# A change to a kernel

A Trainium2 kernel in raw Bass. Each change is traced through the code before it is run; then its result is given, and at the end why.

## The inputs

From the reference program:

~~~python
D_MODEL = 1024
BATCH = 1
SEQ = 512
DEPTH = 1
D_POOL = D_MODEL
POOL_GROUPS = 4
POOL_GROUP_DIM = D_POOL // POOL_GROUPS
POOL_WINDOWS = (2, 4, 8, 16)
D_MLSTM = D_MODEL
MLSTM_HEADS = 4
HEAD_DIM = D_MLSTM // MLSTM_HEADS
N_DIRS = 2
CONV_WIDTH = 5
CHUNK = 128
N_BRANCHES = 2
EPS = 1e-6
NEG_INIT = -1e30
SPLIT_SIZES = (D_POOL, D_POOL, D_MLSTM, D_MLSTM, D_MLSTM, D_MLSTM, D_MLSTM,
               2 * N_DIRS * MLSTM_HEADS, D_MODEL, D_MODEL)
D_IN = 2 * D_POOL + 5 * D_MLSTM + 2 * N_DIRS * MLSTM_HEADS + N_BRANCHES * D_MODEL
DEPTH_2 = 2
HEAD_DIM_2 = 64
A_Q_HEADS = 6
A_KV_HEADS = 2
WINDOW = 128
B_HEADS = 6
MOBA_BLOCK = 256
MOBA_TOPK = 3
MOBA_Q_CHUNK = 64
C_HEADS = 12
FOX_Q_BLOCK = 128
MEM_HEADS = 4
MEM_LEN = 256
EVEN_MIX = (A_Q_HEADS + B_HEADS + MEM_HEADS) * HEAD_DIM_2
ODD_MIX = (C_HEADS + MEM_HEADS) * HEAD_DIM_2
EVEN_IN = sum(EVEN_SPLIT)
ODD_IN = sum(ODD_SPLIT)
N_ALIBI = A_Q_HEADS + B_HEADS
NEG = -1e30
SCALE = HEAD_DIM_2 ** -0.5
def setup_inputs(seed=0):
    out = dict(first_inputs(seed))
    for name, value in second_inputs(seed + 1).items():
        if name != "x":
            out[name + "_2"] = value
    return out
def setup_inputs(seed=0):
    import zlib
    import numpy as np
    out = dict(_drawn_inputs(seed))
    spreads = {}
    factors = {'conv_qk_b': 8.0,
     'b_igate': 8.0,
     'e_norm_2': 8.0,
     'e_qk_norm_2': 8.0,
     'e_sinks_2': 5.937,
     'e_mem_norm_2': 8.0,
     'o_norm_2': 8.0,
     'o_qk_norm_2': 8.0,
     'o_mem_norm_2': 8.0}
    for name, (base, spread) in spreads.items():
        noise = np.random.default_rng([zlib.crc32(name.encode()), seed]).standard_normal(out[name].shape)
        drawn = base * np.exp(spread * noise) if base else spread * noise
        out[name] = __import__('jax').numpy.asarray(drawn.astype(out[name].dtype))
    for name, factor in factors.items():
        out[name] = (out[name] * factor).astype(out[name].dtype)
    return out
~~~

## The kernel

This version passes the check below. Parts that the changes do not touch are left out, as marked.

~~~python
from collections import namedtuple
from contextlib import ExitStack
import numpy as np
import concourse.bass as bass
from concourse import mybir
F32 = mybir.dt.float32
F32R = mybir.dt.float32r
BF16 = mybir.dt.bfloat16
ACT = mybir.ActivationFunctionType
ALU = mybir.AluOpType
AX = mybir.AxisListType
P = 128
D = 1024
KT = D // P
# ... lines 15 to 22 left out
FLOOR = -3e38
# ... lines 24 to 27 left out
UW = S + 2 * PAD
CW = S + TAPS - 1
VW = HD + 2
PROB_AT = {(0, 0): 0, (1, 0): 512, (0, 1): 640, (1, 1): 1024, (0, 2): 1280, (1, 2): 1536, (0, 3): 1920, (1, 3): 2048}
# ... lines 32 to 37 left out
MEM = 256
MT = MEM // P
# ... lines 40 to 45 left out
VC = {}
# ... lines 47 to 70 left out
def edge_constants():
    out = []
    for w in WINDOWS:
        for t0 in (0, S - PAD):
            for t in range(t0, t0 + PAD):
                lo, hi = max(t - w // 2, 0), min(t + w - 1 - w // 2, S - 1)
# ... lines 77 to 87 left out
        self.eng, self.sem, self.n = eng, sem, 0
# ... lines 89 to 92 left out
def hybrid_block_then_two_attention_layers(nc, A, vecs_d, consts_d, out):
    stack = ExitStack()
    with stack:
        base = (nc.sbuf_base + 63) // 64 * 64
        K = 1024
        def at(name, shape, offset, dt=F32):
            return nc.alloc_sbuf_tensor_at(name, shape, dt, offset=base + offset)
        def sem(name):
            return stack.enter_context(nc.semaphore(name))
        HT, OP, RAW, WHI, R0, R1, R2, R3, R4, CST = (
# ... lines 103 to 149 left out
        prob = at("prob", [P, PROB], OP)
        prob_lo = at("prob_lo", [P, PROB], OP, F32R)
        prob_mid = at("prob_mid_hi", [P, S], OP + 13 * K, F32R)
        prob_hi = [[at(f"prob_first_hi{h}", [P, 2 * S], first, F32R), prob_mid,
                    at(f"prob_last_hi{h}", [P, 2 * S], last, F32R)] for h, (first, last) in enumerate(places)]
        hrow = at("hrow", [P, TT, HD], OP + 16 * K)
        hfwd = at("hfwd", [P, 2, HD], OP + 10 * K)
        hsq = at("hsq", [P, HD], OP + 12 * K)
        gbT = at("gbT", [P, KT, S], R2)
        orow1 = at("orow1", [P, TT, D], R0)
        xagain = at("xagain", [P, TT, D], R1)
        gpost = at("gpost", [P, D], R2)
        junk = at("junk", [P, TT, S], R2 + 4 * K)
        memrow = at("memrow", [P, MT, D], R3)
        memn = at("memn", [P, MT, D], R3 + 8 * K)
        memT = [(at(f"memT_hi{i}", [P, KT, MEM], place, F32R), at(f"memT_lo{i}", [P, KT, MEM], place + 8 * K, F32R))
                for i, place in enumerate((OP, R1))]
        hn_sq, hn_rs, hn_hi, hn_lo = ([at(f"{n}{L}", [P, 2, S], place + 4 * i * K, dt) for L, place in enumerate((R3, OP + 16 * K))]
# ... lines 168 to 175 left out
        for name, ntile, vcols, voff in (("e", 12, 512, 24 * K), ("o", 14, 768, 28 * K)):
            LAYERS.append((at("qk_" + name, [P, ntile, S], R1), at("v_" + name, [P, TT, vcols], R1 + voff)))
        op_raw = at("op_raw", [P, KT, S], OP + 16 * K)
        half_sums = [(at(f"half_sum{n}_hi", [P, 4, UC], HT + 8 * n * K, F32R), at(f"half_sum{n}_lo", [P, 4, UC], HT + (8 * n + 4) * K, F32R))
                     for n in range(3)]
        sum_raw = at("sum_raw", [P, 4, UC], R0 + 12 * K)
        sum_less = [at("sum_less_e", [P, 4, UC], R1 + 16 * K), at("sum_less_o", [P, 4, UC], R1 + 20 * K)]
        w_keep = [at("w_keep_e", [P, SLOT], R3), at("w_keep_o", [P, SLOT], R1 + 12 * K)]
# ... lines 184 to 195 stand in the diff
        aux = stack.enter_context(nc.psum_tensor("aux", [P, 4, S], F32))
        def V(name, j=0, n=1):
            return vecs[:, VC[name] + j:VC[name] + j + n]
# ... lines 199 to 223 left out
        tr_hi = sem("tr_hi")
        tr_lo = sem("tr_lo")
# ... lines 226 to 259 left out
        zb_ready = sem("zb_ready")
        post_in = sem("post_in")
        post_ssq = sem("post_ssq")
# ... lines 263 to 268 stand in the diff
        ln_done = sem("ln_done")
        rs_ready = sem("rs_ready")
        hn_done = sem("hn_done")
# ... lines 272 to 301 left out
        y_read = sem("y_banks_read")
        s3_ready = sem("s3_by_pool")
        sum_ready = sem("half_sums_by_vector")
# ... lines 305 to 321 left out
        SEVEN = (0, 1)
        OUT = {L: plan["eo"[L] + "_out"] for L in SEVEN}
# ... lines 324 to 327 left out
        A11_B11, S3_T3, A12_B21, S2_T2, S1_T1, S4_B22, A22_T4 = range(7)
# ... lines 329 to 343 left out
        def wait_unit_done(eng, n):
            if n in OUT_UNITS:
# ... lines 346 to 348 left out
                else:
                    eng.wait_ge(acc_ready, 2 * (OUT[SEVEN[stage_]][1] + u - 4))
# ... lines 351 to 370 left out
        def wait_split(eng, n):
            if n in STAGED:
                eng.wait_ge(term_w_split, LATE * OUT_UNITS[n][0] + OUT_UNITS[n][1] - 2)
                return
            eng.wait_ge(w_split_pool if n in BY_POOL else w_split, splits(n))
# ... lines 376 to 383 left out
        def piece(d, j):
            lo, hi = (P * j, S) if d == 0 else (0, P * (j + 1))
            return lo, hi, slice(PROB_AT[d, j], PROB_AT[d, j] + hi - lo)
        def tr_bank(k):
            return aux[:, k % 4, :]
# ... lines 389 to 422 left out
        for L, q0 in enumerate((10, 12)):
# ... lines 424 to 431 left out
        NP = len(PAIRS[0])
        NQ = NP // 2
# ... lines 434 to 447 left out
        for L in range(2):
# ... lines 449 to 483 left out
        def _(sp):
# ... lines 485 to 591 left out
            stage("e_mem", wview(A["e_w_mem_kv_2"][0]), 0)
            n = plan["e_qk"][0]
            AQ, AK, AV, BQ, BK, BV, MQ, Z = E_COLS
            tiles = [(AQ + HD2 * j, AQ + HD2 * (j + 3)) for j in range(3)] + [AK]
# ... lines 596 to 601 stand in the diff
                for c, w, col in ((0, P, AV), (P, 3 * P, BV)):
                    sp.dma_start(raw4[:, n % SLOTS, :, c:c + w],
                                 E_IN[:, 4 * u:4 * u + 4, col:col + w]).then_inc(w_loaded[n % SLOTS], 16)
# ... lines 605 to 616 left out
            def stage_sevenfold(L, view):
                n, before, at_ = OUT[L][0], L * NP, SEVEN.index(L)
# ... lines 619 to 638 left out
                sp.wait_ge(acc_ready, 2 * (plan["eo"[L] + "_z"][1] + 4))
                stored_term(T2, w_late[:, :], late_in)
                sp.wait_ge(prT_ready, before + NP)
# ... lines 642 to 647 stand in the diff
            narrow(plan["o_f"][0], O_IN, CF, C_HEADS)
            n = plan["o_qk"][0]
            for u in range(6):
# ... lines 651 to 658 left out
            def spread(h):
                if h >= 3:
                    last = max(i for i, job in enumerate(JOBS[1]) if job.bias is not None and job.bias[1] == h - 3)
# ... lines 662 to 672 left out
            at_ = SEVEN.index(1)
            def store(rows, col):
                sp.dma_start(outv[:, rows, col:col + WIDE], xrow[:, rows, col:col + WIDE]).then_inc(stored, 16)
            sp.wait_ge(y_read, 2 * at_ + 2)
            store(slice(0, 2), 0)
            sp.wait_ge(z_read, 2 * at_ + 2)
# ... lines 679 to 687 left out
        def _(pool):
# ... lines 689 to 706 left out
            def split_narrow(n, width, groups):
# ... lines 708 to 714 left out
                hi = whi[:, slot, 0:KT * P].rearrange("p (k c) -> p k c", k=KT)
                lo = wlo[:, slot, 0:KT * P].rearrange("p (k c) -> p k c", k=KT)
# ... lines 717 to 725 left out
            for b in range(len(BATCHES)):
# ... lines 727 to 731 left out
                nc.gpsimd.tensor_tensor(b21, b21, b22, ALU.subtract).then_inc(terms_made, 1)
            for u in range(4):
                split(plan["e_z"][0] + u)
            def third_sum(L):
                for k in range(4):
# ... lines 737 to 740 left out
                    nc.gpsimd.tensor_tensor(op_lo[:, k, late], op_raw[:, k, late], op_hi[:, k, late].bitcast(F32),
                                            ALU.subtract).then_inc(s3_ready, 1)
            def out_weights(L):
# ... lines 744 to 747 left out
                wait_unit_done(pool, n + A12_B21 - SLOTS)
# ... lines 749 to 759 left out
            nc.gpsimd.tensor_tensor(both[:, :, 32:32 + C_HEADS], src, both[:, :, 0:C_HEADS].bitcast(F32),
                                    ALU.subtract).then_inc(w_split_pool, 1)
# ... lines 762 to 767 left out
        def _(act):
# ... lines 769 to 772 left out
            def weight_heads(upto):
                while seen["unit"] <= min(upto, UNITS - 1):
# ... lines 775 to 780 left out
                    if n in IN_HALVES:
                        nc.scalar.activation(whi[:, slot, 0:SLOT // 2], raw[:, slot, 0:SLOT // 2], ACT.Copy).then_inc(w_hi_half, 1)
# ... lines 783 to 785 left out
                    else:
                        nc.scalar.activation(whi[:, slot, :], raw[:, slot, :], ACT.Copy).then_inc(w_hi, 1)
            def weight_head_second_half(n):
                slot = n % SLOTS
                nc.scalar.activation(whi[:, slot, SLOT // 2:SLOT], raw[:, slot, SLOT // 2:SLOT], ACT.Copy).then_inc(w_hi, 1)
            def squares(src, dst, tiles, col, wait):
                for t in range(tiles):
                    wait(t)
                    square(src, dst, t, col)
                    root(col + t)
# ... lines 796 to 799 left out
            def root(c):
                act.wait_ge(rssq_ready, seen["rssq"])
                nc.scalar.activation(small[:, c:c + 1], small[:, c:c + 1], ACT.Sqrt, scale=1.0 / D,
                                     bias=small[:, 14:15]).then_inc(rsd_ready, 1)
            def heads_of_transposes(gain, dst, cols, bank=tr_bank, tiles=range(KT)):
                for k in tiles:
                    seen["tr"] += 1
# ... lines 807 to 812 stand in the diff
                nc.scalar.activation(dst, src, ACT.Copy).then_inc(hi_ready, 1)
            def evac(a, s, half, dst, func, **kw):
                act.wait_ge(acc_ready, a * 2 + 1 + half)
# ... lines 816 to 818 left out
            def stage(name, dst, func, bias=None):
                n0, a0, units = plan[name]
                act.wait_ge(acc_free, a0)
                for u in range(units):
                    for half in range(2):
                        j = u * 2 + half
                        kw = {} if bias is None else {"bias": V(bias[0], j + bias[1])}
# ... lines 826 to 835 left out
            heads_of_transposes("pre_g", ht_hi, S, first_bank)
            weight_heads(2)
            def softplus_of_minus_abs(src, tmp):
                step(nc.scalar.activation(tmp, src, ACT.Abs))
                step(nc.scalar.activation(tmp, tmp, ACT.Exp, scale=-1.0))
# ... lines 841 to 843 left out
            for u in range(units):
                for half in range(2):
                    evac(a0 + u, (a0 + u) % 2, half, uT[:, 2 * u + half:2 * u + half + 1, PAD:PAD + S], ACT.Copy)
# ... lines 847 to 865 left out
            for d in range(2):
                nc.scalar.activation(floorc[:, :, d, :], gmT[:, :, 1, d, 0:HEADS], ACT.Exp, scale=-1.0).then_inc(floor_ready, 1)
# ... lines 868 to 876 left out
            def qk_silu(u):
                for half in range(2):
                    j = u * 2 + half
                    act.wait_ge(conv_ready, j + 1)
                    nc.scalar.activation(qkT[:, j:j + 1, :], cacc[:, j % 4:j % 4 + 1, :], ACT.Silu,
                                         bias=V("conv_b", j)).then_inc(silu_ready, 1)
# ... lines 883 to 906 left out
            def heads_of_qk(h):
                for part, tiles in enumerate(heads_tiles(h)):
                    nc.scalar.activation(qk_hi[h][part][:], qkT[:, tiles, :], ACT.Copy).then_inc(qk_hi_ready, 1)
            def heads_of_probabilities(h):
                act.wait_ge(p_ready, TT * (h + 1))
                for c, (lo, hi) in enumerate(CHUNKS):
                    nc.scalar.activation(prob_hi[h][c][:], prob[:, lo:hi], ACT.Copy).then_inc(prob_hi_ready, 1)
# ... lines 914 to 919 left out
            def decays():
                for j in range(TT):
                    for d in range(2):
# ... lines 923 to 926 left out
                        nc.scalar.activation(tile, tile, ACT.Exp, scale=-1.0).then_inc(d_ready, 1)
# ... lines 928 to 930 left out
            for h in range(HEADS):
# ... lines 932 to 942 left out
                for t in range(TT):
# ... lines 944 to 951 left out
                    nc.scalar.activation(hfwd[:, t % 2, :], aux[:, b, 0:HD], ACT.Copy,
                                         scale=small[:, 16 + 2 * (t % 2):17 + 2 * (t % 2)]).then_inc(hf_ready, 1)
# ... lines 954 to 956 left out
                nc.scalar.activation(small[:, 8:12], small[:, 4:8], ACT.Exp, scale=-0.5).then_inc(hrs_ready, 1)
# ... lines 958 to 970 left out
            memv = A["mem_2"][0].rearrange("(t p) d -> p t d", p=P)
            act.dma_start(memrow[:], memv).then_inc(mem_in, 16)
            act.dma_start(masks2[:], consts_d[:, 2 * P + 2 * S:]).then_inc(masks2_in, 16)
            stage("gb", gbT, ACT.Sigmoid, ("b_merge", KT))
            squares(memrow, memn, MT, 20, lambda t: act.wait_ge(mem_in, 16))
# ... lines 976 to 981 left out
            act.dma_start(gpost[:], A["norm_post_g"][0:1, :].to_broadcast([P, D])).then_inc(post_in, 16)
# ... lines 983 to 991 left out
                square(xrow, xnrow, t, 0)
                root(t)
# ... lines 994 to 1002 stand in the diff
                act.wait_ge(post_ssq, TT + t + 1)
                nc.scalar.activation(small[:, 4 + t:5 + t], stats[:, 5, 2 * t + 1:2 * t + 2], ACT.Sqrt, scale=1.0 / D,
# ... lines 1005 to 1016 left out
            def head_norm_rsqrt(cols):
                n0 = seen["hn"]
                for n in (n0, n0 + 1):
# ... lines 1020 to 1022 left out
                    nc.scalar.activation(hn_rs[L][:, n % 2, 0:cols], aux[:, n % 2, 0:cols], ACT.Ln, scale=1.0 / HD2,
                                         bias=small[:, 14:15]).then_inc(ln_done, 1)
                for n in (n0, n0 + 1):
                    act.wait_ge(ln_done, n + 1)
                    nc.scalar.activation(hn_rs[L][:, n % 2, 0:cols], hn_rs[L][:, n % 2, 0:cols], ACT.Exp, scale=-0.5).then_inc(rs_ready, 1)
                seen["hn"] += 2
            def value_rows(a, dst, tiles, u):
                act.wait_ge(acc_free, a)
                for half in range(2):
                    act.wait_ge(acc_ready, 2 * a + 1 + half)
                    src = acc[:, 2 * (a % 2) + half, :]
                    if tiles == TT:
                        ins = nc.scalar.activation(dst[:, 2 * half:2 * half + 2, UC * u:UC * u + UC],
                                                   src.rearrange("p (t c) -> p t c", t=2), ACT.Copy)
# ... lines 1037 to 1041 left out
            for L, name in enumerate("eo"):
                qk, vv = LAYERS[L]
                hn_base = seen["hn"]
                def heads_of_parts(parts):
                    for part in parts:
                        hi, whole, _ = split_operand(L, part)
                        act.wait_ge(hn_done, hn_base + part.tile + (1 if part.kind == "m" else 3))
                        nc.scalar.activation(hi, whole, ACT.Copy).then_inc(part_hi_ready, 1)
# ... lines 1050 to 1092 left out
                def half_of_z(hu):
# ... lines 1094 to 1096 left out
                    nc.scalar.activation(zT[:, hu % 2, :], z_bank, ACT.Tanh, scale=0.5).then_inc(th_ready, 1)
                def probabilities_of(p):
                    if pairs[p][0].sink is not None:
# ... lines 1100 to 1103 left out
                        at_ = VC["sinks"] + pairs[p][0].sink
                        nc.scalar.activation(pr[:, pr_slot(p, 0):pr_slot(p, 0) + 2, pairs[p][0].keys],
                                             vecs[:, at_:at_ + A_HEADS // 2 + 1:A_HEADS // 2], ACT.Copy).then_inc(sink_ready, 1)
                    for e, job in enumerate(pairs[p]):
                        i = 2 * p + e
                        act.wait_ge(nm_ready, 2 * pairs_done + i + 1)
                        if e == 0 and job.sink is not None:
                            act.wait_ge(sink_ready, p + 1)
                        tile = pr[:, pr_slot(p, e), 0:job.keys + (job.sink is not None)]
                        if job.bias is None and pairs_done + p >= 3:
                            act.wait_ge(prT_ready, pairs_done + p - 2)
                        nc.scalar.activation(tile, tile if job.bias is not None else logit_bank(L, p, e)[:, 0:job.keys], ACT.Exp,
                                             scale=-1.0, bias=stats[:, 1, i:i + 1],
                                             accum_out=stats[:, 2, i:i + 1]).then_inc(pr_ready, 1)
                def normalised(p):
                    act.wait_ge(ri_ready, pairs_done + p + 1)
                    for e, job in enumerate(pairs[p]):
                        tile = pr[:, pr_slot(p, e), 0:job.keys]
                        nc.scalar.activation(tile, tile, ACT.Copy,
                                             scale=stats[:, 4, 2 * p + e:2 * p + e + 1]).then_inc(norm_ready, 1)
                def staged_weight_head(u):
                    n, at_ = OUT[L][0], SEVEN.index(L)
                    slot = (n + u) % SLOTS
                    wait_unit_done(act, n + u - SLOTS)
                    source, landed, count = {S2_T2: (w_late, late_in, 16 * at_ + 16),
                                             S1_T1: (w_again[L], again_in, 16 * at_ + 16),
                                             S4_B22: (w_mixed, mixed_in, 32 * at_ + 32),
                                             A22_T4: (w_keep[L], keep_in, 48 * at_ + 48)}[u]
                    act.wait_ge(landed, count)
                    nc.scalar.activation(whi[:, slot, :], source[:], ACT.Copy).then_inc(term_w_hi, 1)
                def half_sum_head(m, ks=slice(0, 4), sums=0):
                    act.wait_ge(sum_ready, 3 * SEVEN.index(L) + sums)
# ... lines 1136 to 1143 stand in the diff
                        normalised(2 * i - 1)
                    if i < NQ:
                        probabilities_of(2 * i)
                    if out_due(i) is not None:
# ... lines 1148 to 1152 left out
                    if i < NQ:
                        normalised(2 * i)
                        probabilities_of(2 * i + 1)
                pairs_done += NP
                half_sum_head(0, slice(3, 4), 2)
                half_sum_head(1, sums=2)
# ... lines 1159 to 1172 stand in the diff
            seen = {"rssq": 0, "rsd": 0, "tr": 0, "t": 0, "lo": 0, "hn": 0, "arg": 0, "unit": 0}
            v = nc.vector
            def weight_rests(upto):
                while seen["unit"] <= min(upto, UNITS - 1):
# ... lines 1177 to 1181 left out
                    if n in IN_HALVES:
                        dve.wait_ge(w_hi_half, IN_HALVES.index(n) + 1)
                        half = slice(0, SLOT // 2)
                        v.tensor_tensor(wlo[:, slot, half], raw[:, slot, half], whi[:, slot, half].bitcast(F32),
                                        ALU.subtract).then_inc(w_split_half, 1)
# ... lines 1187 to 1191 left out
                    v.tensor_tensor(wlo[:, slot, :], raw[:, slot, :], whi[:, slot, :].bitcast(F32),
                                    ALU.subtract).then_inc(w_split, 1)
            def weight_rest_second_half(n):
                slot, half = n % SLOTS, slice(SLOT // 2, SLOT)
                dve.wait_ge(w_hi, splits(n))
                v.tensor_tensor(wlo[:, slot, half], raw[:, slot, half], whi[:, slot, half].bitcast(F32),
                                ALU.subtract).then_inc(w_split, 1)
            def normalise(src, dst, tiles, col):
                for t in range(tiles):
                    scale_rows(src, dst, t, col)
            def scale_rows(src, dst, t, col):
# ... lines 1203 to 1206 left out
                v.tensor_scalar(dst[:, t, :], src[:, t, :], c, None, ALU.mult).then_inc(xn_ready, 1)
            def rests_of_transposes(gain, hi, lo, cols, bank=tr_bank, tiles=range(KT)):
                for k in tiles:
                    seen["tr"] += 1
# ... lines 1211 to 1216 stand in the diff
                v.tensor_tensor(lo, src, hi.bitcast(F32), ALU.subtract).then_inc(lo_ready, 1)
            def tile_written(ins):
                ins.then_inc(t_ready, 1)
# ... lines 1220 to 1231 left out
            v.tensor_scalar(factors[:], ident[:], small[:, 3:4], None, ALU.mult).then_inc(factors_ready, 1)
            dve.wait_ge(pre_gain_in, 16)
            rests_of_transposes("pre_g", ht_hi, ht_lo, S, first_bank)
            G = lambda i, lo=0, hi=64: grow[lo:hi, i, :]
# ... lines 1236 to 1238 left out
            at_ = VC["b_if"]
            v.tensor_scalar(G(0), gates_bank[0:64, :], vecs[0:64, at_:at_ + 1], None, ALU.add)
            v.tensor_scalar(G(1), gates_bank[64:128, :], vecs[64:128, at_:at_ + 1], None, ALU.add).then_inc(acc_free, 1)
# ... lines 1242 to 1245 left out
            for g, w in enumerate(WINDOWS):
                dve.wait_ge(acc_free, a0 + g + 1)
                for j in (2 * g, 2 * g + 1):
# ... lines 1249 to 1251 left out
                    cur, lo, hi, shift = 0, 1, UW, 1
                    while 2 * shift < w:
                        lo, hi = lo + shift, hi - shift
# ... lines 1255 to 1354 left out
            def decay_args(h, j):
                for d in range(2):
                    lo, hi, cols = piece(d, j)
# ... lines 1358 to 1360 left out
                    v.scalar_tensor_tensor(prob[:, cols], rowmax_all[:, d, lo:hi], gcol[:, j, d, h:h + 1],
                                           mask, ALU.subtract, ALU.max).then_inc(arg_ready, 1)
            def probabilities(h):
# ... lines 1364 to 1366 left out
                for j in range(TT):
# ... lines 1368 to 1370 left out
                    for d in range(2):
                        n = 2 * (TT * h + j) + d
                        lo, hi, cols = piece(d, j)
# ... lines 1374 to 1377 left out
            def rests_of_qk(h):
                for part, tiles in enumerate(heads_tiles(h)):
                    dve.wait_ge(qk_hi_ready, 2 * h + part + 1)
                    v.tensor_tensor(qk_lo[:, tiles, :], qkT[:, tiles, :], qk_hi[h][part][:].bitcast(F32),
                                    ALU.subtract).then_inc(qk_split, 1)
            def rests_of_probabilities(h):
                dve.wait_ge(p_ready, TT * (h + 1))
                for c, (lo, hi) in enumerate(CHUNKS):
                    dve.wait_ge(prob_hi_ready, len(CHUNKS) * h + c + 1)
                    v.tensor_tensor(prob_lo[:, lo:hi], prob[:, lo:hi], prob_hi[h][c][:].bitcast(F32),
                                    ALU.subtract).then_inc(prob_split, 1)
# ... lines 1389 to 1407 left out
            for h in range(HEADS):
                if 0 < h and h + 1 < HEADS:
                    rests_of_qk(h + 1)
                for t in range(TT):
# ... lines 1412 to 1421 left out
                    v.scalar_tensor_tensor(hrow[:, t, :], aux[:, b + 1, 0:HD], small[:, c + 1:c + 2], hfwd[:, t % 2, :],
                                           ALU.mult, ALU.add).then_inc(hb_ready, 1)
# ... lines 1424 to 1451 left out
            normalise(memrow, memn, MT, 20)
            n0, a0, units = plan["pb"]
            dve.wait_ge(acc_free, a0)
            for u in range(units):
                for half in range(2):
                    j = 2 * u + half
                    dve.wait_ge(acc_ready, 2 * (a0 + u) + 1 + half)
                    ins = v.tensor_tensor(gbT[:, j, :], acc[:, 2 * ((a0 + u) % 2) + half, :], gbT[:, j, :], ALU.mult)
# ... lines 1460 to 1474 left out
            def gain(c, t):
                dve.wait_ge(post_ssq, TT * c + t + 1)
                cols = slice(WIDE * c, WIDE * c + WIDE)
                ins = v.tensor_tensor(orow1[:, t, cols], wide_bank(a0, t), gpost[:, cols], ALU.mult)
                if t % 2:
                    ins.then_inc(acc_free, 1)
            weight_rests(n0 + 3)
            for t in range(TT):
# ... lines 1483 to 1491 stand in the diff
                if t % 2:
                    dve.wait_ge(acc_free, a0 + 3 + t // 2)
                step(v.reciprocal(small[:, 4 + t:5 + t], small[:, 4 + t:5 + t]))
                v.scalar_tensor_tensor(xrow[:, t, :], orow1[:, t, :], small[:, 4 + t:5 + t], xagain[:, t, :],
                                       ALU.mult, ALU.add).then_inc(x_rows, 1)
# ... lines 1497 to 1510 left out
            def head_norm_split(half, cols):
# ... lines 1512 to 1515 left out
                v.tensor_tensor(hn_lo[L][:, n % 2, 0:cols], hn_sq[L][:, n % 2, 0:cols], hn_hi[L][:, n % 2, 0:cols].bitcast(F32),
                                ALU.subtract).then_inc(sq_split, 1)
            def head_norm_scale(n, a, dst, gain):
                dve.wait_ge(acc_free, a + 1)
                dve.wait_ge(rs_ready, n + 1)
                v.scalar_tensor_tensor(dst, dst, gain, hn_rs[L][:, n % 2, 0:dst.shape[-1]],
                                       ALU.mult, ALU.mult).then_inc(hn_done, 1)
            done = 0
            for L, name in enumerate("eo"):
# ... lines 1525 to 1559 left out
                def rests_of_parts(parts):
                    for part in parts:
                        hi, whole, lo = split_operand(L, part)
                        dve.wait_ge(part_hi_ready, split_number(L, part))
                        v.tensor_tensor(lo, whole, hi.bitcast(F32), ALU.subtract).then_inc(part_split, 1)
# ... lines 1565 to 1590 left out
                def biased(p, e):
# ... lines 1592 to 1595 left out
                    kind, h, slope = job.bias
                    least = stats[:, 1, 2 * p + e:2 * p + e + 1]
                    scale, start = 1.0, -FLOOR
# ... lines 1599 to 1602 left out
                    else:
                        full = masks2[:, 0:S] if kind == "dist" else masks2[:, S + P:S + P + 2 * WIN]
                        bias = full[:, full.shape[-1] - job.keys:]
                        scale = slope
# ... lines 1607 to 1649 left out
                def half_sum_rest(m, ks=slice(0, 4), part=0):
                    dve.wait_ge(sum_hi, 4 * SEVEN.index(L) + part)
                    hi, lo = half_sums[m]
                    v.tensor_tensor(lo[:, ks, :], (sum_less[L], sum_raw, sum_less[L])[m][:, ks, :], hi[:, ks, :].bitcast(F32),
                                    ALU.subtract).then_inc(sum_split, 1)
                def staged_weight_rest(u):
                    at_ = SEVEN.index(L)
                    slot = (OUT[L][0] + u) % SLOTS
                    source = {S2_T2: w_late, S1_T1: w_again[L], S4_B22: w_mixed, A22_T4: w_keep[L]}[u]
                    dve.wait_ge(term_w_hi, LATE * at_ + u - 2)
                    v.tensor_tensor(wlo[:, slot, :], source[:], whi[:, slot, :].bitcast(F32),
                                    ALU.subtract).then_inc(term_w_split, 1)
# ... lines 1662 to 1670 left out
                def y_into_rows(e):
                    at_ = SEVEN.index(L)
                    dve.wait_ge(term_ready, TERMS * at_ + 2 * A12_B21 + e + 1)
                    dve.wait_ge(x_read, X_READS * at_ + e + 1)
                    into_rows(aux[:, e, :], e, 0).then_inc(y_read, 1)
                for i in range(NQ + 2):
                    A, B = 2 * i, 2 * i + 1
                    if i == NQ + 1 and L in SEVEN:
                        first_sums(range(3)).then_inc(sum_ready, 1)
# ... lines 1680 to 1696 left out
                    if out_due(i) is not None:
                        gated_out(out_due(i))
                    if 1 <= i <= NQ:
                        turned(A - 2)
                    if i < NQ:
                        reciprocals(A)
                    if i < NQ:
                        if pairs[B][0].bias is None:
# ... lines 1705 to 1708 left out
                    if out_due(i) is not None:
                        j, cols = out_due(i), y_cols(L, out_due(i))
                        if L in SEVEN and j == KT - 1:
                            first_sums((3,)).then_inc(sum_ready, 1)
                        rest(y_tile(L, j)[:, cols], op_hi[:, j, cols], op_lo[:, j, cols])
                done += NP
                def out_by_seven():
                    at_, a = SEVEN.index(L), OUT[L][1]
                    half_sum_rest(0, slice(3, 4), 2)
                    dve.wait_ge(sum_split, 4 * at_ + 2)
                    for k in range(4):
                        ins = v.tensor_tensor(sum_less[L][:, k, :], y_tile(L, k + 4)[:, 0:UC], sum_less[L][:, k, :], ALU.subtract)
                    ins.then_inc(sum_ready, 1)
# ... lines 1722 to 1725 left out
                    x_into_rows(S2_T2, 1, 3, 0)
                    staged_weight_rest(S4_B22)
# ... lines 1728 to 1742 stand in the diff
                        if L:
                            if e:
                                ins.then_inc(rows_done, 1)
                        elif e == 0:
                            ins.then_inc(x_rows, 1)
                            weight_rests(plan["o_mem"][0])
                        else:
# ... lines 1750 to 1756 stand in the diff
                        dve.wait_ge(acc_ready, 2 * (a + 1) + e + 1)
                        dve.wait_ge(x_read, X_READS * at_ + 3 + e)
# ... lines 1759 to 1763 left out
                        else:
# ... lines 1765 to 1768 left out
                            weight_rests(plan["o_mem"][0] + 1)
# ... lines 1770 to 1772 left out
        def _(pe):
            seen = {"xn": 0, "tr": 0, "hn": 0}
# ... lines 1775 to 1850 left out
            def next_tile(before, k):
# ... lines 1852 to 1855 left out
                pe.wait_ge(tr_lo, before + k + 1)
            def memory_transposes(tiles):
                if tiles[0] == 0:
                    seen["xn"] += MT
                    pe.wait_ge(xn_ready, seen["xn"])
                for k in tiles:
                    pe.wait_ge(tr_lo, seen["tr"] - 3)
                    for t in range(MT):
                        ins = nc.tensor.transpose(aux[:, k % 4, P * t:P * t + P], memn[:, t, P * k:P * k + P], ident[:])
                    ins.then_inc(tr_ready, 1)
                    seen["tr"] += 1
# ... lines 1867 to 1885 left out
            def gates_of_rest(k):
                pe.wait_ge(tr_lo, k + 1)
                return mm(gates_bank, whi[:, 0, P * k:P * k + P], ht_lo[:, k, :], start=False, stop=k == KT - 1)
            for k in range(KT):
                pe.wait_ge(tr_hi, k + 1)
# ... lines 1891 to 1958 left out
            def values(h):
# ... lines 1960 to 1962 left out
                for t in range(TT):
                    if t >= 2:
                        pe.wait_ge(hb_ready, TT * h + t - 1)
                    for d in range(2):
                        keys = range(0, t + 1) if d == 0 else range(t, TT)
                        for j in keys:
                            out_ = aux[:, 2 * (t % 2) + d, 0:VW]
                            at_ = PROB_AT[d, j] + P * (t - j if d == 0 else t)
# ... lines 1971 to 2019 left out
                mm(aux[:, n % 2, 0:cols], bones_r[:], hn_lo[L][:, n % 2, 0:cols], start=False, stop=True).then_inc(ssq_ready, 1)
                seen["hn"] += 1
# ... lines 2022 to 2030 stand in the diff
                    for t in tiles:
                        seen["xn"] += 1
# ... lines 2033 to 2039 left out
                for t in range(MT):
                    if t:
                        first_transposes(range(TT))
                    for k in range(KT):
                        c = k * UC
                        ins = product(acc[:, 2 * (a % 2) + t, 0:UC], memT[L][0][:, k, P * t:P * t + P],
                                      memT[L][1][:, k, P * t:P * t + P], whi[:, n % SLOTS, c:c + UC],
                                      wlo[:, n % SLOTS, c:c + UC], k == 0, k == KT - 1)
                    ins.then_inc(acc_ready, 1)
                split_before = seen["tr"]
                seen["tr"] += KT
# ... lines 2051 to 2112 left out
                def term(L, u, e, ks=range(4)):
                    n, a, _ = OUT[L]
                    bank = {A12_B21: aux[:, e, :], S3_T3: z_pair_bank(L, e), A22_T4: z_pair_bank(L, e)}.get(u, x_bank(L, e))
                    slot, opens = (n + u) % SLOTS, u in (A11_B11, S3_T3, A12_B21)
                    for k in ks:
                        if u in (S2_T2, S1_T1, S4_B22):
                            hi, lo = half_sums[(S2_T2, S1_T1, S4_B22).index(u)]
                            at_, tile = slice(P * e, P * e + P), k
                        else:
                            hi, lo = op_hi, op_lo
                            first = UC if u in (S3_T3, A22_T4) else 0
                            at_, tile = slice(first + P * e, first + P * e + P), k + (4 if u in (A12_B21, A22_T4) else 0)
                        w = slice(WIDE * k, WIDE * k + WIDE)
                        mm(bank, hi[:, tile, at_], whi[:, slot, w], start=opens and k == 0, stop=False, skip_group_check=True)
                        mm(bank, lo[:, tile, at_], whi[:, slot, w], start=False, stop=False, skip_group_check=True)
                        ins = mm(bank, hi[:, tile, at_], wlo[:, slot, w], start=False, stop=k == 3, skip_group_check=True)
                    if ks[-1] == 3:
                        ins.then_inc(acc_ready if u in (S4_B22, A22_T4) else term_ready, 1)
                def later_terms(L):
                    n, at_ = OUT[L][0], SEVEN.index(L)
                    term(L, S3_T3, 1)
                    wait_split(pe, n + A12_B21)
                    for k in range(4):
                        pe.wait_ge(lo_ready, 32 + 8 * L + k + 5)
                        for e in range(2):
                            term(L, A12_B21, e, (k,))
                    for m, u in enumerate((S2_T2, S1_T1, S4_B22)):
                        wait_split(pe, n + u)
                        for e in range(2):
                            pe.wait_ge(x_read, X_READS * at_ + 2 * m + e + 1)
                            if m == 0 and e == 0:
                                pe.wait_ge(sum_split, 4 * at_ + 1)
                                term(L, u, e, range(3))
                                pe.wait_ge(sum_split, 4 * at_ + 2)
                                term(L, u, e, (3,))
# ... lines 2148 to 2161 stand in the diff
                n_out, a_out, _ = plan[name + "_out"]
                pe.wait_ge(acc_free, plan[name + "_z"][1] - 1)
                pe.wait_ge(hn_done, seen["hn"])
                def logits(p):
                    first = pairs[p][0]
                    forget = first.bias is not None and first.bias[0] == "forget"
# ... lines 2168 to 2182 left out
                def banks_free(p):
                    if p == 1:
                        pe.wait_ge(acc_free, plan[name + "_z"][1])
                    if p >= 2:
                        pe.wait_ge(nm_ready if pairs[p - 2][0].bias is not None else pr_ready, 2 * (done + p - 1))
                def triangles(p):
                    if pairs[p][0].bias is None or pairs[p][0].bias[0] != "forget":
# ... lines 2190 to 2305 left out
~~~

## The check

Each version is built for the chip and then run in the instruction-level simulator with its race detector on. The run must end, and the outputs must be finite and agree with the reference within bounds. A version can fail by a data race, a semaphore race, a deadlock, NaN or inf, wrong values, a read of memory that it has not written, or a refusal by the build. The simulator fills memory that was never written with NaN and refuses most reads of bytes that still belong to an earlier tile.

## Change 1, to the kernel above

~~~diff
--- before.py
+++ after.py
@@ -184,12 +184,15 @@
         w_again = [at("w_again_e", [P, SLOT], R1 + 24 * K), at("w_again_o", [P, SLOT], R1 + 28 * K)]
         w_late = at("w_late", [P, SLOT], HT + 16 * K)
         term_parts = at("term_parts", [P, 2, 4, WIDE], R0)
-        memrow_again = at("memrow_again", [P, MT, D], HT + 24 * K)
+        memT_o = [at("memT_o_hi", [P, KT, MEM], OP + 16 * K, F32R), at("memT_o_lo", [P, KT, MEM], OP + 24 * K, F32R)]
+        memT_o_both = at("memT_o_both", [P, 2 * KT * MEM], OP + 16 * K)
+        memT_back = at("memT_back", [P, 2 * KT * MEM], R1)
         w_mixed = at("w_mixed", [P, SLOT], R0 + 4 * K)
         qk_parts_lo = [at("qk_e_lo", [P, 12, S], R1, F32R), at("qk_o_lo", [P, 14, S], R1, F32R)]
         mk_lo = at("mk_lo", [P, 2, MEM], CST + 9 * K, F32R)
         T1, T3, T4, T2 = range(4)
         terms_dram = nc.dram_tensor("weight_terms", (2, 4, P, 4, WIDE), F32, kind="Internal").ap()
+        memT_dram = nc.dram_tensor("memory_of_last_layer", (P, 2 * KT * MEM), F32, kind="Internal").ap()
         rowmax_dram = nc.dram_tensor("rowmax_rows", (64, S), F32, kind="Internal").ap()
         csum_dram = nc.dram_tensor("csum_rows", (C_HEADS, S), F32, kind="Internal").ap()
         acc = stack.enter_context(nc.psum_tensor("acc", [P, 4, S], F32))
@@ -263,6 +266,9 @@
         post_bias = sem("post_bias")
         post_sd = sem("post_sd")
         mem_in = sem("mem_in")
+        mem_o_hi = sem("memory_of_last_layer_hi")
+        mem_o_out = sem("memory_of_last_layer_stored")
+        mem_o_in = sem("memory_of_last_layer_back")
         sq_ready = sem("sq_ready")
         sq_split = sem("sq_split")
         ssq_ready = sem("ssq_ready")
@@ -596,6 +602,9 @@
             tiles += [BQ + P * j for j in range(3)] + [BK + P * j for j in range(3)] + [MQ, MQ + P]
             for u in range(6):
                 halves(n + u, E_IN, tiles[2 * u:2 * u + 2])
+                if u == 0:
+                    sp.wait_ge(tr_lo, 2 * KT)
+                    sp.dma_start(memT_dram, memT_o_both[:]).then_inc(mem_o_out, 16)
             for u in range(2):
                 n = plan["e_v"][0] + u
                 slot_free(n)
@@ -642,6 +651,10 @@
                 quarter(L, view, quarters_of(w_mixed), WIDE, 1, mixed_in)
                 wait_split(sp, n + A12_B21)
                 stored_term(T4, keep[:, :], keep_in)
+                if L == 0:
+                    sp.wait_ge(sum_ready, 3)
+                    sp.wait_ge(mem_o_out, 16)
+                    sp.dma_start(memT_back[:], memT_dram).then_inc(mem_o_in, 16)
             stage_sevenfold(0, wview(A["e_w_out_2"][0]))
             stage("o_mem", wview(A["o_w_mem_kv_2"][0]), 0)
             CQ, CK, CV, CF, MQ, Z = O_COLS
@@ -807,6 +820,11 @@
                     act.wait_ge(tr_ready, seen["tr"])
                     nc.scalar.activation(dst[:, k, :], bank(k)[:, 0:cols], ACT.Copy,
                                          scale=V(gain, k)).then_inc(tr_hi, 1)
+            def heads_of_memory(tiles):
+                for k in tiles:
+                    heads_of_transposes("e_mem", memT[0][0], MEM, tiles=(k,))
+                    nc.scalar.activation(memT_o[0][:, k, :], tr_bank(k)[:, 0:MEM], ACT.Copy,
+                                         scale=V("o_mem", k)).then_inc(mem_o_hi, 1)
             def head(src, dst):
                 seen["hi"] += 1
                 act.wait_ge(t_ready, seen["hi"])
@@ -994,9 +1012,9 @@
             weight_heads(n0 + 3)
             for t in range(TT):
                 post_square(0, t)
-            heads_of_transposes("e_mem", memT[0][0], MEM, tiles=range(4))
+            heads_of_memory(range(4))
             weight_heads(n0 + 4)
-            heads_of_transposes("e_mem", memT[0][0], MEM, tiles=range(4, KT))
+            heads_of_memory(range(4, KT))
             for t in range(TT):
                 post_square(1, t)
                 act.wait_ge(post_bias, t + 1)
@@ -1136,8 +1154,6 @@
                     nc.scalar.activation(half_sums[m][0][:, ks, :], (sum_less[L], sum_raw, sum_less[L])[m][:, ks, :],
                                          ACT.Copy).then_inc(sum_hi, 1)
                 for i in range(NQ + 2):
-                    if L == 0 and i == NQ + 1:
-                        act.dma_start(memrow_again[:], memv).then_inc(mem_in, 16)
                     if z_due(i) is not None:
                         half_of_z(z_due(i))
                     if 1 <= i <= NQ:
@@ -1159,14 +1175,9 @@
                 staged_weight_head(S1_T1)
                 half_sum_head(2, sums=3)
                 staged_weight_head(S4_B22)
-                if L == 0:
-                    wait_split(act, OUT[L][0] + A12_B21)
-                    squares(memrow_again, memn, MT, 20, lambda t: act.wait_ge(mem_in, 32))
                 staged_weight_head(A22_T4)
                 if L == 0:
-                    heads_of_transposes("o_mem", memT[1][0], MEM, tiles=range(4))
                     weight_heads(plan["o_mem"][0])
-                    heads_of_transposes("o_mem", memT[1][0], MEM, tiles=range(4, KT))
         @block.vector
         def _(dve):
             step = Steps(dve, dve_step)
@@ -1211,6 +1222,14 @@
                     dve.wait_ge(tr_hi, seen["tr"])
                     v.scalar_tensor_tensor(lo[:, k, :], bank(k)[:, 0:cols], V(gain, k),
                                            hi[:, k, :].bitcast(F32), ALU.mult, ALU.subtract).then_inc(tr_lo, 1)
+            def rests_of_memory(tiles):
+                for k in tiles:
+                    for kept, gain, (hi, lo) in ((mem_o_hi, "o_mem", memT_o), (tr_hi, "e_mem", memT[0])):
+                        dve.wait_ge(kept, seen["tr"] - KT + 1 if kept is mem_o_hi else seen["tr"] + 1)
+                        ins = v.scalar_tensor_tensor(lo[:, k, :], tr_bank(k)[:, 0:MEM], V(gain, k),
+                                                     hi[:, k, :].bitcast(F32), ALU.mult, ALU.subtract)
+                    ins.then_inc(tr_lo, 1)
+                    seen["tr"] += 1
             def rest(src, hi, lo):
                 seen["lo"] += 1
                 dve.wait_ge(hi_ready, seen["lo"])
@@ -1483,9 +1502,9 @@
                 gain(0, t)
                 part = stats[:, 5, 2 * t:2 * t + 1]
                 v.tensor_scalar(part, part, 1.0 / D, EPS, ALU.mult, ALU.add).then_inc(post_bias, 1)
-            rests_of_transposes("e_mem", *memT[0], MEM, tiles=range(4))
+            rests_of_memory(range(4))
             weight_rests(n0 + 4)
-            rests_of_transposes("e_mem", *memT[0], MEM, tiles=range(4, KT))
+            rests_of_memory(range(4, KT))
             for t in range(TT):
                 gain(1, t)
                 dve.wait_ge(post_sd, t + 1)
@@ -1728,15 +1747,11 @@
                     x_into_rows(S1_T1, 0, 2, 1)
                     staged_weight_rest(A22_T4)
                     x_into_rows(S1_T1, 1, 3, 1)
-                    if L == 0:
-                        normalise(memrow_again, memn, MT, 20)
                     for e in range(2):
                         y_into_rows(e)
                     for e in range(2):
                         dve.wait_ge(x_read, X_READS * at_ + 5 + e)
                         z_into_rows(e)
-                    if L == 0:
-                        rests_of_transposes("o_mem", *memT[1], MEM, tiles=range(4))
                     for e in range(2):
                         dve.wait_ge(acc_ready, 2 * a + e + 1)
                         ins = into_rows(x_bank(L, e), e, 1)
@@ -1750,7 +1765,6 @@
                             ins.then_inc(acc_free, 1)
                             dve.wait_ge(acc_free, a + 1)
                             dve.sem_inc(x_rows, 1)
-                            rests_of_transposes("o_mem", *memT[1], MEM, tiles=range(4, KT))
                             scale_rows(xrow, xnrow, 0, 0)
                             scale_rows(xrow, xnrow, 1, 0)
                     for e in range(2):
@@ -2022,9 +2036,11 @@
             done = 0
             for L, name in enumerate("eo"):
                 qk, vv = LAYERS[L]
-                pe.wait_ge(tr_lo, seen["tr"])
                 if L == 0:
+                    pe.wait_ge(tr_lo, seen["tr"])
                     pe.wait_ge(consts_r_ready, 1)
+                else:
+                    pe.wait_ge(mem_o_in, 16)
                 n0, a0, _ = plan[name + "_mem"]
                 by_channels(n0, a0, n0 % SLOTS, a0 % 2, *memT[L], MEM)
                 def first_transposes(tiles):
@@ -2148,14 +2164,9 @@
                             else:
                                 pe.wait_ge(sum_split, 4 * at_ + m + 2)
                                 term(L, u, e)
-                    if L == 0:
-                        pe.wait_ge(y_read, 2 * at_ + 2)
-                        memory_transposes(range(4))
                     wait_split(pe, n + A22_T4)
                     pe.wait_ge(z_read, 2 * at_ + 1)
                     term(L, A22_T4, 0)
-                    if L == 0:
-                        memory_transposes(range(4, KT))
                     pe.wait_ge(z_read, 2 * at_ + 2)
                     term(L, A22_T4, 1)
                 pairs = PAIRS[L]
~~~

### Trace

**Step 1. The hunks in order.**
- Allocations: `memrow_again` goes. `memT_o` hi/lo at OP+16K and OP+24K, `memT_o_both` over both, `memT_back` at R1 (16K), and `memT_dram` arrive.
- Semaphores `mem_o_hi`, `mem_o_out`, `mem_o_in` are added.
- SP, `e_qk`, u == 0: wait `tr_lo` 16, then store `memT_o_both` to DRAM, incrementing `mem_o_out`.
- SP, `stage_sevenfold`, L == 0: wait `sum_ready` 3 and `mem_o_out` 16, then load `memT_back`, incrementing `mem_o_in`.
- ACT: `heads_of_memory` writes `memT[0][0]` and `memT_o[0]` from one aux bank. The second memory load, squares and heads go.
- DVE: `rests_of_memory` writes both lo halves. The second normalise and rests go.
- PE: for L = 1 the `tr_lo` wait becomes `mem_o_in` 16. The second memory transposes and a `y_read` wait go.

**Step 2. Sizes and operands.** `[P, KT, MEM]` is 8 × 256 × 4 = 8K, so hi plus lo fills OP+16K..32K. `memT_o_both` has 4096 floats, 16K, and `memT_back` equals `memT[1]` (R1 hi, R1+8K lo). Both DMAs are F32 to F32, so SP casts nothing. PSUM is read by ACT and DVE only, one PSUM tensor input each. The matmul reads R1 under F32R names while the DMA wrote an F32 alias; the bits are those of values already written as F32R. Whether the builder objects is not shown.

**Step 3. Split loop by hand.** DVE `seen["tr"]` is 8 after `pre_g`. For k = 0 it waits `mem_o_hi` 8-8+1 = 1, then `tr_hi` 9, and the second op raises `tr_lo` to 9. For k = 4: `mem_o_hi` 5, `tr_hi` 13, `tr_lo` 13. For k = 7: 8, 16, 16. ACT produces `tr_hi` k+9 and then `mem_o_hi` k+1, so no cycle arises. Could ACT and DVE meet in one aux bank? DVE first waits `mem_o_hi`, attached to ACT's last read of that bank. PE reuses bank k % 4 only after `tr_lo`, which follows both DVE reads on a strict-FIFO engine. The banks are clean.

**Step 4. Values.** The old second pass normalised the same `mem_2` rows into `memn`, then applied gain `o_mem`. Now the same transposed tile is multiplied by `V("o_mem", k)`. The split is `bank*gain - hi`, as for `e_mem`. The numbers agree.

**Step 5. Is OP+16K free when ACT first writes it?** `memT[0]` is written over OP..OP+16K at the same moments. Placement of `op_hi` and `op_lo` is left out, as are PE's order lines around the first output projection. `hrow` ended long before. Nothing printed contradicts the write.

**Step 6. The store.** SP waits `tr_lo` 2*KT = 16. That covers DVE's lo writes and, through DVE's waits on `mem_o_hi` 8, ACT's hi writes. The source is complete and written. SP can reach 16, since unit 0 of `e_qk` comes after the `e_mem` weights in its stream.

**Step 7. When does the store finish reading OP+16K..32K?** Completion is known by `mem_o_out` reaching 16. It is a new name, so every use stands in the diff, and the single waiter is `sp.wait_ge(mem_o_out, 16)` before the reload, after `sp.wait_ge(sum_ready, 3)`. Who writes those bytes earlier? `op_raw = at("op_raw", [P, KT, S], OP + 16 * K)` covers exactly this range. In layer 0, `third_sum(L)` has Pool read `op_raw[:, k, late]` for k 0..3, so those bytes are written first. The writing line is left out, but those reads require it, and SEVEN = (0, 1) includes layer 0.

**Step 8. Is there another chain?** `sum_ready` increments in layer 0 are `first_sums(range(3))`, `first_sums((3,))` and the one in `out_by_seven`. All belong to the end of attention, where gated outputs exist. So SP's wait on `mem_o_out` lies downstream of the `op_raw` writes and cannot hold them back. ACT, DVE, Pool and PE never wait on it. Could later SP weight loads imply completion? SP continues with `halves(n + u)` and raises `w_loaded`; those show only their own transfers. The Trainium skill's DMA page says completion is not FIFO per issuing engine, and that a full semaphore count is what tells a DMA has finished. The store's read and the `op_raw` write are unordered. In time the store is likely done well before, but nothing orders it.

**Step 9. The reload into R1.** R1..R1+16K held `qk_e` parts 0..7, and logits read their lo parts. `sum_ready` 3 follows DVE's gated outputs, which follow the PE products that follow all logits. `sum_less_e` at R1+16K and `w_again_e` at R1+24K lie outside the 16K. The DRAM read waits `mem_o_out`. This load is ordered as far as the lines show.

**Step 10. Deadlock at that wait?** The third `sum_ready` needs `sum_split` 2, which needs ACT's `half_sum_head`. Those need no SP transfer issued later: `stored_term(T4, keep...)` and the mixed quarters precede the new wait. PE then receives `mem_o_in`. No cycle is found.

**Step 11. Removed waits on PE.** `y_read` guarded aux banks 0 and 1 before memory transposes. Layer 1's row transposes now write aux first, after `xn_ready` for rows 0 and 1. `scale_rows(xrow, xnrow, 0, 0)` comes after both `y_into_rows` calls on DVE, which closes it. For layer 1, `by_channels` lost the DVE order given by `tr_lo`; its own acc wait is left out. Counts of `tr`, `xn` and `rssq` fall on all sides together: `tr` is 8, 16, 24 up to layer 1.

**Step 12. Weighing.** The values, counts, banks and reload hold on the printed lines. The DMA store out of OP+16K..32K has no waiter before layer 0 overwrites that range as `op_raw`. This is an unordered read against write, met before anything in layer 1. The remaining doubt is how strictly the detector treats one queue's transfers and the unseen `op_raw` writer. The forecast is a data race.

Verdict before the run: it fails with a data race (chance of passing: 36 in 100).

### Result

The version read memory that it had not written, or went out of bounds.

~~~text
RuntimeError: Attempt to read data for sbuf tensor memT_o_both_169 (id: 126) accessed memory that's potentially conflicting with
  - memT_o_hi_167 (line 99, 
~~~

## Trying a fix

The message, cut after its first entry, refuses a read of `memT_o_both_169` (id: 126) because its bytes conflict with `memT_o_hi_167`; line 99 is the `alloc_sbuf_tensor_at` call inside `at`. ACT and DVE write OP+16K..32K as `memT_o`, then `sp.dma_start(memT_dram, memT_o_both[:])` reads those bytes under a name never written. The semaphore counts are met; the ownership is wrong. The store must read both `memT_o` tensors. The reload repeats the slip: SP writes `memT_back`, PE reads `memT[1]`. An in-place ACT copy supplies the written F32R names, whereas an F32R destination would make SP's DMA cast. The store also lacks a wait before `op_raw` reuses its range; the likely writers follow the attention loops' start.

~~~diff
--- before.py
+++ after.py
@@ -186,6 +186,5 @@
         term_parts = at("term_parts", [P, 2, 4, WIDE], R0)
         memT_o = [at("memT_o_hi", [P, KT, MEM], OP + 16 * K, F32R), at("memT_o_lo", [P, KT, MEM], OP + 24 * K, F32R)]
-        memT_o_both = at("memT_o_both", [P, 2 * KT * MEM], OP + 16 * K)
-        memT_back = at("memT_back", [P, 2 * KT * MEM], R1)
+        memT_back = at("memT_back", [P, 2, KT, MEM], R1)
         w_mixed = at("w_mixed", [P, SLOT], R0 + 4 * K)
         qk_parts_lo = [at("qk_e_lo", [P, 12, S], R1, F32R), at("qk_o_lo", [P, 14, S], R1, F32R)]
@@ -193,5 +192,5 @@
         T1, T3, T4, T2 = range(4)
         terms_dram = nc.dram_tensor("weight_terms", (2, 4, P, 4, WIDE), F32, kind="Internal").ap()
-        memT_dram = nc.dram_tensor("memory_of_last_layer", (P, 2 * KT * MEM), F32, kind="Internal").ap()
+        memT_dram = nc.dram_tensor("memory_of_last_layer", (P, 2, KT, MEM), F32, kind="Internal").ap()
         rowmax_dram = nc.dram_tensor("rowmax_rows", (64, S), F32, kind="Internal").ap()
         csum_dram = nc.dram_tensor("csum_rows", (C_HEADS, S), F32, kind="Internal").ap()
@@ -270,4 +269,5 @@
         mem_o_out = sem("memory_of_last_layer_stored")
         mem_o_in = sem("memory_of_last_layer_back")
+        mem_o_ready = sem("memory_of_last_layer_ready")
         sq_ready = sem("sq_ready")
         sq_split = sem("sq_split")
@@ -605,5 +605,6 @@
                 if u == 0:
                     sp.wait_ge(tr_lo, 2 * KT)
-                    sp.dma_start(memT_dram, memT_o_both[:]).then_inc(mem_o_out, 16)
+                    for part in range(2):
+                        sp.dma_start(memT_dram[:, part, :, :], memT_o[part][:].bitcast(F32)).then_inc(mem_o_out, 16)
             for u in range(2):
                 n = plan["e_v"][0] + u
@@ -654,5 +655,5 @@
                 if L == 0:
                     sp.wait_ge(sum_ready, 3)
-                    sp.wait_ge(mem_o_out, 16)
+                    sp.wait_ge(mem_o_out, 32)
                     sp.dma_start(memT_back[:], memT_dram).then_inc(mem_o_in, 16)
             stage_sevenfold(0, wview(A["e_w_out_2"][0]))
@@ -1154,4 +1155,5 @@
                     nc.scalar.activation(half_sums[m][0][:, ks, :], (sum_less[L], sum_raw, sum_less[L])[m][:, ks, :],
                                          ACT.Copy).then_inc(sum_hi, 1)
+                act.wait_ge(mem_o_out, 32)
                 for i in range(NQ + 2):
                     if z_due(i) is not None:
@@ -1178,4 +1180,7 @@
                 staged_weight_head(A22_T4)
                 if L == 0:
+                    act.wait_ge(mem_o_in, 16)
+                    for part in range(2):
+                        nc.scalar.activation(memT[1][part][:], memT_back[:, part, :, :], ACT.Copy).then_inc(mem_o_ready, 1)
                     weight_heads(plan["o_mem"][0])
         @block.vector
@@ -1693,4 +1698,5 @@
                     dve.wait_ge(x_read, X_READS * at_ + e + 1)
                     into_rows(aux[:, e, :], e, 0).then_inc(y_read, 1)
+                dve.wait_ge(mem_o_out, 32)
                 for i in range(NQ + 2):
                     A, B = 2 * i, 2 * i + 1
@@ -2041,5 +2047,5 @@
                     pe.wait_ge(consts_r_ready, 1)
                 else:
-                    pe.wait_ge(mem_o_in, 16)
+                    pe.wait_ge(mem_o_ready, 2)
                 n0, a0, _ = plan[name + "_mem"]
                 by_channels(n0, a0, n0 % SLOTS, a0 % 2, *memT[L], MEM)
~~~

Every read now uses the name that wrote its bytes. Two stores give `mem_o_out` 32, two copies give `mem_o_ready` 2, and copying values already rounded keeps them. ACT's wait on `mem_o_in` needs only transfers that SP issues before `o_mem` weights, so no cycle appears. No space is added. The remaining risk is an unseen user of OP+16K..32K or R1 outside the waits, or a builder objection to the aliasing copy. A pass is somewhat likelier than not. Chance of passing: 64 in 100.

The patched version passed the check.

The run confirms that reads under the written names pass. By the code the check is quieted: the same bytes move, and no chip ran the patched version. The ACT copies and the waits at the attention loops add order that no run tested alone. The first run stopped before the reload, so no run shows PE's read of `memT_back`'s bytes refused. "lacks a wait" rests on guessed writers; later SP load counts likely order that read. "needs only transfers" is false: the reload also waits for `sum_ready` 3.

## Why change 1 failed

The deciding rule is the check's own: most reads of bytes that still belong to an earlier tile are refused, so a read like this store's must use the name that last wrote them, whatever the semaphores say. Before the change both memory passes wrote `memT` and PE read `memT` by the same names. For the bytes, the `tr_lo` wait already covers DVE's writes and, through DVE's `mem_o_hi` waits, ACT's.

The trace in hindsight. Step 6 went wrong with "The source is complete and written". It followed the bytes and the semaphores but not the name. Step 2 noticed the same pattern at R1 and left it as something the builder might object to, though the check states the simulator's rule. Step 9 then passed the reload without returning to it.

Step 8 is also weak. It said later SP loads "show only their own transfers". Within one queue of one DMA engine, a later packet's write comes after an earlier packet's read. The store spans 128 partitions, so it uses 16 engines, and later SP weight loads into 128 partitions likely use the same rings. Their full counts therefore likely order the store's read before `op_raw` is written.

Step 12 therefore forecast the wrong fault for this run. The run stopped at the refused read. The patched version adds waits on `mem_o_out` in ACT and DVE, so its pass does not tell whether the race detector would have objected without them, and it does not settle the chip.

To carry over. When a change adds a second tensor over existing SBUF bytes, check that every read, by an engine or a DMA, uses the name that last wrote them; for most reads, matching addresses and a sound wait do not satisfy this simulator.
